# A change to a kernel

A Trainium2 kernel in raw Bass. Each change is traced through the code before it is run; then its result is given, and at the end why.

## The inputs

From the reference program:

~~~python
D_MODEL = 1024
BATCH = 1
SEQ = 256
DEPTH = 1
N_MIXERS = 3
N_LAYERS_A = len(range(0, DEPTH, N_MIXERS))
N_LAYERS_B = len(range(1, DEPTH, N_MIXERS))
N_LAYERS_C = len(range(2, DEPTH, N_MIXERS))
DEEPNORM_ALPHA = (2.0 * DEPTH) ** 0.25
DEEPNORM_BETA = (8.0 * DEPTH) ** -0.25
LN_EPS = 1e-5
A_HEADS = 8
A_HEAD_DIM = D_MODEL // A_HEADS
MOBA_BLOCK = 256
MOBA_TOPK = 3
MOBA_Q_CHUNK = 16
REL_BUCKETS = 32
REL_MAX_DIST = 128
B_GROUPS = 8
B_WIDTH = 2 * D_MODEL
B_CHUNK = 128
C_HEADS = 4
C_KEY_DIM = D_MODEL // 2
C_VAL_DIM = D_MODEL
C_DK = C_KEY_DIM // C_HEADS
C_DV = C_VAL_DIM // C_HEADS
C_GATE_RANK = 16
C_GATE_NORMALIZER = 16.0
C_CHUNK = 64
C_IN_WIDTH = 2 * C_KEY_DIM + 2 * C_VAL_DIM + C_GATE_RANK
N_EXPERTS = 32
TOP_K = 4
D_EXPERT = D_MODEL
SWIGLU_LIMIT = 7.0
SWIGLU_ALPHA = 1.702
MOE_ROW_BLOCK = 128
MIX_WIDTH = D_MODEL
HGRN_WIDTH = MIX_WIDTH // 2
HGRN_HEADS = 4
HGRN_HEAD_DIM = HGRN_WIDTH // HGRN_HEADS
CONV_WIDTH = MIX_WIDTH - HGRN_WIDTH
CONV_K = 3
def setup_inputs(seed=0):
    out = dict(first_inputs(seed))
    for name, value in second_inputs(seed + 1).items():
        if name != "x":
            out[name + "_2"] = value
    return out
def setup_inputs(seed=0):
    import zlib
    import numpy as np
    out = dict(_drawn_inputs(seed))
    spreads = {}
    factors = {'moe_b_gate_up': 8.0, 'moe_b_down': 7.851, 'hgrn_norm_g_2': 2.713}
    for name, (base, spread) in spreads.items():
        noise = np.random.default_rng([zlib.crc32(name.encode()), seed]).standard_normal(out[name].shape)
        drawn = base * np.exp(spread * noise) if base else spread * noise
        out[name] = __import__('jax').numpy.asarray(drawn.astype(out[name].dtype))
    for name, factor in factors.items():
        out[name] = (out[name] * factor).astype(out[name].dtype)
    return out
~~~

## The kernel

This version passes the check below. Parts that the changes do not touch are left out, as marked.

~~~python
from contextlib import ExitStack
import numpy as np
import concourse.bass as bass
from concourse import mybir
P = 128
T, D = 256, 1024
NT = T // P
KC = D // P
H = 8
N_EXP, TOPK, FE = 32, 4, 1024
CAP = 64
EXTRA = T * TOPK // (CAP + 1)
EXTRA_AFTER = 8
RESIDUAL_AT = 24
HG = 4
CB = 4
FF = 2816
FB = FF // P
UPG = FB // 2
# ... lines 20 to 25 left out
SLOT = 4096
SLOTS = 9
PIECES_E = 6
SPLIT_X, SCRATCH, W2_FIRST, SPLIT_FIRST, SPLIT_LAST = 0, 1, 3, 6, 8
W2_PLACES = 6
SPLITS = 3
IN_PIECES = 14
PAIRS = H // 2
IN_PARTS = 3 * PAIRS
HALF = SLOT // 2
A_FIRST, A_PLACES = 1, 10
# ... lines 37 to 43 stand in the diff
                      ("item", EXTRA), ("item64", EXTRA), ("strict", P), ("incl", P), ("own", N_EXP),
                      ("thresholds", 3), ("index", 1)):
    _C[_name] = (_c, _c + _width)
    _c += _width
CONSTS = -(-_c // 8) * 8
def shape_constants():
# ... lines 50 to 68 left out
    for n, m in enumerate(LEVELS):
# ... lines 70 to 78 left out
def build(nc, x, xT, rel_bias, a_w_in, a_w_out, ln_g, ln_b, w_router, b_router, w_gu, b_gu, w_down, b_down,
          w_in2, w_out2, conv_w, ffn_up, ffn_conv, ffn_down, hgrn_g, pre_mix_g, post_mix_g, pre_ffn_g,
# ... lines 81 to 83 left out
    with ExitStack() as ctx:
        def sb(name, shape, start, dt=f32):
            return nc.alloc_sbuf_tensor_at(name, shape, dt, offset=SBUF_BASE + 4 * start)
        def sem(name):
            return ctx.enter_context(nc.semaphore(name))
        f32r = mybir.dt.float32r
        ring = sb("ring", [P, SLOTS * SLOT], 0)
        x_hi, x_lo = (sb(n, [P, KC, T], SPLIT_X * SLOT + j * KC * T, f32r) for j, n in enumerate(("x_hi", "x_lo")))
        w_hi, w_lo = (sb(n, [P, SPLITS, HALF], SPLIT_FIRST * SLOT + j * SPLITS * HALF, f32r)
# ... lines 93 to 97 left out
        vcol = sb("vcol", [P, 164], SLOTS * SLOT + 13720 + CONSTS + 2 * P)
        bank = [ctx.enter_context(nc.psum_tensor(f"bank{b}", [P, 512], f32)) for b in range(8)]
        def const(name, rows=P):
# ... lines 101 to 163 left out
        bgu = at(10240, 2, 512, rows=64)
        bdown = at(11264, D, rows=N_EXP)
        count = at(12288, 1, rows=N_EXP)
        over = at(12289, 3, rows=N_EXP)
        blocks = at(12292, 1, rows=N_EXP)
        span = at(12294, 2)
        span64 = at(12296, 1, rows=N_EXP)
        from_first = at(12300, EXTRA)
        owner = at(12316, EXTRA)
        gatesT = at(12332, T, rows=N_EXP)
        placeT = at(12588, T, rows=N_EXP)
        item_place = at(12844, NT, EXTRA)
        item_gate = at(12876, NT, EXTRA)
        item_exp = at(12908, EXTRA + 1, rows=1).bitcast(i32)
        x2 = at(0, NT, D)
        xn = at(2048, NT, D)
        gc = at(2048, CB, T)
        cm = at(3072, CB, T + 2)
        q2 = at(4112, HG, T)
        lf = at(5136, HG, T)
        k2 = at(6160, HG, T)
        cum = at(7184, HG, T)
        cum2 = at(8208, HG, T)
# ... lines 187 to 193 left out
        def scratch(start, *dims):
            start += SCRATCH * SLOT
            v = ring[:, start:start + int(np.prod(dims))]
            return v.rearrange("p (a b) -> p a b", a=dims[0]) if len(dims) == 2 else v
        zl = scratch(0, HG, T)
        kl = scratch(1024, HG, T)
        ql = scratch(2048, HG, T)
        o_tok = scratch(0, NT, 512)
        att = scratch(3072, 8, P)
# ... lines 203 to 209 stand in the diff
        a32 = at(7696, 2, T)
        up_sb = scratch(5632, 2, 2 * (T + 2))
        cv = scratch(6664, 2, 2 * T)
        sgt = at(10400, 2, T)
        y_out = at(8208, NT, D)
        def a_lo_of(f):
            return a_lo[f // 16][:, f % 16, :]
# ... lines 217 to 221 left out
        hi_ready, lo_ready, piece_used = sem("hi_ready"), sem("lo_ready"), sem("piece_used")
# ... lines 223 to 227 left out
        w2_in = [sem(f"w2_in{s}") for s in range(W2_PLACES)]
# ... lines 229 to 251 left out
                                                    sem("act_ready"))
        actT_ps, actT_ready, selgT_ps, selgT_ready = (sem("actT_ps"), sem("actT_ready"), sem("selgT_ps"),
                                                      sem("selgT_ready"))
        y_ready, prod_ready, moe_done = sem("y_ready"), sem("prod_ready"), sem("moe_done")
        var_ready, rough_ready = sem("var_ready"), sem("rough_ready")
# ... lines 257 to 271 stand in the diff
        cv_ready, cv_tap = sem("cv_ready"), sem("cv_tap")
        down_ps, down_sq, y_done, out_done = sem("down_ps"), sem("down_sq"), sem("y_done"), sem("out_done")
        dve_step, act_step = sem("dve_step"), sem("act_step")
        EXTRA_DVE = dict(sel=1, bias=2, selg=3, hg=4, hu=5, prod=6, act=7)
        EXTRA_ACT = dict(xe=1, xeT=2, sig=3, actT=4, selgT=5, y=6)
        EXTRA_PE = dict(xe=1, xeT=2, gate_up=6, actT=7, selgT=8, down=10, done=11)
# ... lines 278 to 286 left out
                self.n += 1
                ins.then_inc(self.step, 1)
                self.eng.wait_ge(self.step, self.n)
        def row(v, n):
            return v.rearrange("(a n) -> a n", a=1).to_broadcast([P, n])
# ... lines 292 to 305 stand in the diff
        w2_count, seen = {}, [0] * W2_PLACES
        for pos, _, _ in w2_loads:
            seen[pos % W2_PLACES] += 16
            w2_count[pos] = seen[pos % W2_PLACES]
        def a_place(p):
            start = A_FIRST * SLOT + p % A_PLACES * HALF
            return ring[:, start:start + HALF]
# ... lines 313 to 319 stand in the diff
        assert len(pieces) == PIECES
        def place_free(place):
            return max(k for k in range(N_EXP * PIECES_E) if k % SLOTS == place) + 1
        def expert_piece(s):
            if s < 4:
                return w_gu, s * 256, 2
            return w_down, (s - 4) * 512, 4
        def like(buffer, p):
            v = buffer[:, p % SPLITS, :]
            if p == OUT1 + SPLITS:
                v = (x_hi if buffer is w_hi else x_lo).rearrange("p c n -> p (c n)")
            if p >= DOWN or OUT1 <= p < IN2:
# ... lines 332 to 338 stand in the diff
            for j in range(2):
                part = slice(j * HALF // 2, (j + 1) * HALF // 2)
                sp.dma_start(at(0, 2 * D)[:, part], xT[:, part]).then_inc(xb_in if j else xa_in, 16)
                sp.dma_start(a_place(0)[:, part], a_w_in[0, :, part]).then_inc(attn_w[0] if j else first_in, 16)
            for p in range(1, 8):
                sp.dma_start(a_place(p), a_w_in[p, :, :]).then_inc(attn_w[p % 8], 16)
                if p == 1:
                    sp.dma_start(cst[:, :], consts[:, :]).then_inc(rest_in, 16)
            sp.wait_ge(xT_lo, 2)
            sp.dma_start(x_tok, x.rearrange("(t p) d -> p t d", p=P)).then_inc(x_in, 16)
            for p in range(8, IN_PARTS):
                sp.wait_ge(lo_ready, max(p - 7, p - A_PLACES + 1))
                sp.dma_start(a_place(p), a_w_in[p, :, :]).then_inc(attn_w[p % 8], 16)
            def a_free(s):
                return min(2 * (s - A_FIRST) + 2, IN_PARTS) if s != A_FIRST else IN_PARTS
            for g in range(2):
                sp.wait_ge(lo_ready, a_free(A_OUT[g]))
                sp.dma_start(slot(A_OUT[g], 4), a_w_out[g * 512:(g + 1) * 512, :].rearrange("(c p) n -> p c n", p=P)
                             ).then_inc(a_out_in[g], 16)
            def load_piece(n):
                src, row0, a = expert_piece(n % PIECES_E)
                sp.dma_start(slot(n % SLOTS, a),
                             src[n // PIECES_E, row0:row0 + a * P, :].rearrange("(p c) n -> p c n", p=P)
                             ).then_inc(ring_in[n % SLOTS], 16)
            for n in (4, 5, A_FIRST):
                sp.wait_ge(lo_ready, a_free(n))
                load_piece(n)
            for g in range(2):
                sp.wait_ge(lo_ready, OUT1 + 2 * g + 2)
                load_piece(A_OUT[g])
            sp.wait_ge(out_ps, NT)
# ... lines 370 to 373 left out
            for n in range(SLOTS, first_late):
                sp.wait_ge(piece_done, n - SLOTS + 1)
                load_piece(n)
            sp.wait_ge(items_ready, 1)
            n_extra = sp.value_load(item_exp[0:1, EXTRA:EXTRA + 1], min_val=0, max_val=EXTRA)
            with sp.Fori(0, EXTRA) as i:
                with sp.If(i < n_extra):
                    e = sp.value_load(item_exp[0:1, bass.ds(i, 1)], min_val=0, max_val=N_EXP - 1)
                    sp.wait_ge(extra_pe, extra_item(i))
                    for s in range(PIECES_E):
                        src, row0, a = expert_piece(s)
                        sp.dma_start(slot((first_late + s) % SLOTS, a),
                                     src[bass.ds(e, 1), row0:row0 + a * P, :].rearrange("o (p c) n -> p (o c) n", p=P)
                                     ).then_inc(extra_in, 16)
            sp.wait_ge(extra_pe, extra_item(n_extra) - 1)
            for n in range(first_late, N_EXP * PIECES_E):
                sp.wait_ge(piece_done, n - SLOTS + 1)
                load_piece(n)
# ... lines 392 to 408 stand in the diff
                sp.wait_ge(y_done, n + 1)
                sp.dma_start(out[t * P:(t + 1) * P, cols], y_out[:, t, cols]).then_inc(out_done, 16)
            sp.wait_ge(out_done, 16 * 2 * NT)
        @block.gpsimd
        def _(pool):
# ... lines 414 to 419 left out
            for start, rows, src in ((4, 8, pre_mix_g), (12, 8, pre_ffn_g)):
                pool.dma_start(vrow_b[start:start + rows, :], src.rearrange("(c p) -> c p", p=P)).then_inc(vrow_in, 16)
# ... lines 422 to 456 left out
        def _(pe):
            mm = pe.matmul
            def turn(dst, src, rows=P):
                return pe.transpose(dst, src, ident[0:rows, 0:rows])
            def product(p, dst, tokens_stationary=False, fresh=0):
                pe.wait_ge(*((first_lo, 1) if p == 0 else (lo_ready, p + 1)))
                hi, lo = (v[:, p % SPLITS, :].rearrange("p (c n) -> p c n", c=KC) for v in (w_hi, w_lo))
                for j in range(2):
                    part = slice(j * P, (j + 1) * P)
                    for c in range(KC):
                        if p == 0 and j == 0 and c == KC // 2:
                            pe.wait_ge(xT_lo, 2)
                            pe.wait_ge(lo_ready, 1)
                        if fresh and j == 0:
                            pe.wait_ge(hT_hi, fresh * KC - KC + c + 1)
                            pe.wait_ge(hT_lo, fresh * KC - KC + c + 1)
                        for n, (w, a) in enumerate(((hi, x_hi), (hi, x_lo), (lo, x_hi))):
                            lhs, rhs = (a[:, c, part], w[:, c, :]) if tokens_stationary else (w[:, c, part], a[:, c, :])
# ... lines 475 to 507 left out
            for r in range(IN_PARTS):
                j, part = r // 3, r % 3
                if r >= 3:
                    pe.wait_ge(*((proj_dve, j) if part == 1 else (proj_act, 2 * j - (part == 0))))
                for half, last in enumerate(product(IN1 + r, bank[4 + part], part == 2)):
                    if half:
                        last.then_inc(proj_ps, 1)
                    elif r == 0:
                        pe.wait_ge(rel_in, 48)
                        mm(bank[7][0:H, :], relb_sb, bucket_sb, start=True, stop=True).then_inc(rel_ps, 1)
# ... lines 518 to 546 left out
            def out_part(q, t):
                pe.wait_ge(lo_ready, OUT1 + q + 1)
                for h in (2 * q, 2 * q + 1):
                    hi, lo = (like(v, OUT1 + q)[:, h % 2, :] for v in (w_hi, w_lo))
                    a_hi, a_lo = (v[:, h, t * P:(t + 1) * P] for v in (o_hi, o_lo))
# ... lines 552 to 596 left out
            mm(bank[0][:, N_EXP:2 * N_EXP], before, chosen[:, 1, :], start=False, stop=True).then_inc(rank_ps, 1)
# ... lines 598 to 610 left out
            def add_bias():
                for half in range(2):
                    for q in range(2):
                        rows = slice(q * 32, q * 32 + 32)
# ... lines 615 to 633 left out
            def scatter(t, first=False):
                for half in range(2):
                    rows = slice(half * 64, half * 64 + 64)
# ... lines 637 to 651 left out
            for i in range(N_EXP):
# ... lines 653 to 700 left out
                if i == 0:
                    pe.sem_inc(extra_pe, 1)
                    pe.wait_ge(blocks_ready, 1)
                    mm(bank[4][:, 2:3], const("strict", N_EXP), blocks, start=True, stop=True)
                    mm(bank[4][:, 3:4], const("incl", N_EXP), blocks, start=True, stop=True).then_inc(span_ps, 1)
# ... lines 706 to 763 left out
            for r in range(8):
                if r < 4:
                    pe.wait_ge(hT_lo, min(KC, 2 * r + 2))
                for last in product(IN2 + r, bank[r], r >= 4, fresh=r == 0):
                    pass
                last.then_inc(r2_ps, 1)
            def level(n):
                if n == 0:
                    pe.wait_ge(k_ready, 2)
# ... lines 773 to 778 left out
                for b in range(2):
                    for j in range(4):
                        h, t = 2 * b + j // 2, j % 2
                        last = mm(bank[6 + b][:, j * P:(j + 1) * P], ks[:, h, t * P:(t + 1) * P],
# ... lines 783 to 785 left out
            for r in range(8, 14):
                pe.wait_ge(*((lfm_ready, 2), (q_ready, 2), (v_ready, 2))[(r - 8) // 2])
                for j, last in enumerate(product(IN2 + r, bank[r - 8])):
                    if j == 1:
                        last.then_inc(r2_ps, 1)
# ... lines 791 to 795 left out
            pe.wait_ge(gc_ready, 2)
            for h in range(HG):
                last = mm(bank[2][:, h * P:(h + 1) * P], kl[:, h, 0:P], ql[:, h, P:T], start=True, stop=True)
            last.then_inc(lv_ps, 1)
            pe.wait_ge(lv_ready, len(LEVELS) + 2)
            pe.wait_ge(gb_ready, 2)
            pe.wait_ge(v_ready, 2)
            for h in range(HG):
                mm(bank[0][:, h * P:(h + 1) * P], att[:, 2 * h, :], v2[:, 0, h * P:(h + 1) * P], start=True, stop=True)
                mm(bank[1][:, h * P:(h + 1) * P], att[:, 2 * h + 1, :], v2[:, 1, h * P:(h + 1) * P],
                   start=True, stop=False)
# ... lines 807 to 823 stand in the diff
                    for t in range(NT):
                        h = 2 * g + j
# ... lines 826 to 835 stand in the diff
            turn_tokens(xn, lambda t: (xn_ready, NT + t + 1), hT_ps)
            for f in range(FB):
                if f >= 2:
                    pe.wait_ge(up_ready, f - 1)
                for last in product(UP + f, bank[4 + f % 2], fresh=2 * (f == 0)):
                    pass
                last.then_inc(up_ps, 1)
            def down(c, t, g):
                n = (DOWN + c // 2) % SPLITS
                hi, lo = (v[:, n, (c % 2) * D + g * 512:(c % 2) * D + (g + 1) * 512] for v in (w_hi, w_lo))
                part = slice(t * P, (t + 1) * P)
                a, b = a_hi[:, c, part], a_lo_of(c)[:, part]
                for k, (x, w) in enumerate(((a, hi), (a, lo), (b, hi))):
                    last = mm(bank[2 * t + g][:, :], x, w, start=c == 0 and k == 0, stop=c == FB - 1 and k == 2)
                return last
            together = FB // 2 - SPLITS
            for p in range(together):
                pe.wait_ge(lo_ready, DOWN + p + 1)
# ... lines 854 to 859 left out
            for t in range(NT):
                for g in range(2):
                    for p in range(together, FB // 2):
                        pe.wait_ge(lo_ready, DOWN + p + 1)
# ... lines 864 to 868 left out
        def _(act):
            link = Link(act, act_step)
            copy = nc.scalar.copy
            activate = nc.scalar.activation
            log_exp = "natural_log_exp_and_others"
            nc.scalar.preload_act_table_set(log_exp)
            def rough_root(n):
                c, k = roots[n]
                act.wait_ge(var_ready, n + 1)
                link(activate(inv_root[:, c:c + k], variance[:, c:c + k], ACT.Ln, scale=1.0 / summed[n]))
                activate(inv_root[:, c:c + k], inv_root[:, c:c + k], ACT.Exp, scale=-0.5).then_inc(rough_ready, 1)
            def split_hi(p):
                act.wait_ge(pieces[p][0], pieces[p][1])
                if SPLITS <= p < OUT1 + SPLITS:
                    act.wait_ge(proj_ps, p - SPLITS + 1)
                elif p == OUT1 + SPLITS:
                    act.wait_ge(proj_ps, IN_PARTS)
                elif IN2 <= p < IN2 + SPLITS:
                    act.wait_ge(piece_done, place_free(SPLIT_LAST))
                elif IN2 + SPLITS <= p < UP + SPLITS:
                    act.wait_ge(r2_ps, p - IN2 - SPLITS + 1)
                elif UP + SPLITS <= p < DOWN + SPLITS:
                    act.wait_ge(up_ps, p - UP - SPLITS + 1)
                elif p >= DOWN + SPLITS:
                    act.wait_ge(piece_used, p - DOWN - SPLITS + 1)
                copy(like(w_hi, p), pieces[p][2]).then_inc(hi_ready, 1)
            def evict_hi(first, gain):
                for c in range(KC):
                    if c % 2 == 0:
                        act.wait_ge(hT_ps, first + c // 2 + 1)
                    activate(x_hi[:, c, :], bank[c // 2][:, c % 2 * T:(c % 2 + 1) * T], ACT.Copy,
                             scale=vcol[:, gain + c:gain + c + 1]).then_inc(hT_hi, 1)
            def split_first(j):
                act.wait_ge(attn_w[0] if j else first_in, 16)
                chunks = slice(j * KC // 2, (j + 1) * KC // 2)
                copy(like(w_hi, 0)[:, chunks, :], pieces[0][2][:, chunks, :]
                     ).then_inc(*((hi_ready, 1) if j else (first_hi, 1)))
            for j in range(2):
                act.wait_ge(xb_in if j else xa_in, 16)
                chunks = slice(j * KC // 2, (j + 1) * KC // 2)
                copy(x_hi[:, chunks, :], x_feat[:, chunks, :]).then_inc(xT_hi, 1)
                split_first(j)
            split_hi(IN1 + 1)
            split_hi(IN1 + 2)
            def exps(h):
# ... lines 914 to 917 left out
                activate(p[:, 0:P], s[:, 0:P], ACT.Exp, bias=neg_max[:, h, 0:1], accum_out=prob_sum[:, h, 0:1])
                activate(p[:, P:3 * P], s[:, P:3 * P], ACT.Exp, bias=neg_max[:, h, 1:2],
                         accum_out=prob_sum[:, h, 1:2]).then_inc(exp_ready, 1)
            def take_probs(h):
# ... lines 922 to 924 left out
                copy(probT[:, h % 2, :], bank[2 + h % 2][:, 0:3 * P]).then_inc(pt_ready, 1)
            def take_values(j):
                act.wait_ge(o_ps, j + 1)
                copy(o_hi[:, 2 * j:2 * j + 2, :], bank[7][:, :].rearrange("p (h n) -> p h n", h=2)).then_inc(o_half, 1)
            for r in range(IN_PARTS):
                j, part = r // 3, r % 3
                act.wait_ge(proj_ps, r + 1)
                src = bank[4 + part][:, :].rearrange("p (c n) -> p c n", c=2)
                if part == 0:
                    activate(qT[:, 2 * j:2 * j + 2, :], src, ACT.Copy, scale=float(P) ** -0.5).then_inc(proj_act, 1)
                if part == 2:
                    copy(v_tok[:, :, j * 256:(j + 1) * 256], src).then_inc(proj_act, 1)
# ... lines 937 to 971 left out
            copy(xe, bank[2][:, :]).then_inc(xe_ready, 1)
            act.wait_ge(xeT_ps, 1)
            copy(xe_rows, bank[2][:, :]).then_inc(xeT_ready, 1)
            for i in range(N_EXP):
                act.wait_ge(hg_ready, i + 1)
                activate(sig, hg, ACT.Sigmoid, scale=SWI_ALPHA).then_inc(sig_ready, 1)
                pause = i == EXTRA_AFTER
                if i + 1 < N_EXP and not pause:
                    act.wait_ge(xe_ps, i + 2)
                    copy(xe, bank[2][:, :]).then_inc(xe_ready, 1)
                act.wait_ge(actT_ps, i + 1)
                copy(act_rows, bank[3][:, :]).then_inc(actT_ready, 1)
                if i + 1 < N_EXP and not pause:
                    act.wait_ge(xeT_ps, i + 2)
                    copy(xe_rows, bank[2][:, :]).then_inc(xeT_ready, 1)
                act.wait_ge(selgT_ps, i + 1)
                copy(gate_rows, bank[0][:, 0:T]).then_inc(selgT_ready, 1)
                act.wait_ge(piece_done, PIECES_E * (i + 1))
                copy(y_item, bank[3][:, :]).then_inc(y_ready, 1)
                if pause:
                    act.wait_ge(items_ready, 1)
                    n_extra = act.value_load(item_exp[0:1, EXTRA:EXTRA + 1], min_val=0, max_val=EXTRA)
                    with act.Fori(0, EXTRA) as k:
                        with act.If(k < n_extra):
                            act.wait_ge(extra_pe, step_of(EXTRA_PE, k, "xe") + EXTRA_FROM)
                            copy(xe, bank[2][:, :]).then_inc(extra_act, 1)
                            act.wait_ge(extra_pe, step_of(EXTRA_PE, k, "xeT") + EXTRA_FROM)
                            copy(xe_rows, bank[2][:, :]).then_inc(extra_act, 1)
                            act.wait_ge(extra_dve, step_of(EXTRA_DVE, k, "hg"))
                            activate(sig, hg, ACT.Sigmoid, scale=SWI_ALPHA).then_inc(extra_act, 1)
                            act.wait_ge(extra_pe, step_of(EXTRA_PE, k, "actT") + EXTRA_FROM)
                            copy(act_rows, bank[3][:, :]).then_inc(extra_act, 1)
                            act.wait_ge(extra_pe, step_of(EXTRA_PE, k, "selgT") + EXTRA_FROM)
                            copy(gate_rows, bank[0][:, 0:T]).then_inc(extra_act, 1)
                            act.wait_ge(extra_pe, step_of(EXTRA_PE, k, "down") + EXTRA_FROM)
                            copy(y_item, bank[3][:, :]).then_inc(extra_act, 1)
                    act.wait_ge(xe_ps, i + 2)
                    copy(xe, bank[2][:, :]).then_inc(xe_ready, 1)
                    act.wait_ge(xeT_ps, i + 2)
                    copy(xe_rows, bank[2][:, :]).then_inc(xeT_ready, 1)
# ... lines 1012 to 1014 left out
            split_hi(IN2)
            rough_root(2)
            rough_root(3)
            split_hi(IN2 + 1)
            for t in range(NT):
                act.wait_ge(x2_ready, t + 1)
                activate(squares_at(t * D, D), x2[:, t, :], ACT.Square, accum_out=ss[:, t:t + 1]).then_inc(x_sq, 1)
                rough_root(4 + t)
            evict_hi(0, 132)
            split_hi(IN2 + 2)
            for b in range(2):
# ... lines 1026 to 1033 stand in the diff
                act.wait_ge(lfm_ready, b + 1)
                z = k2[:, 2 * b:2 * b + 2, :]
                activate(z, z, ACT.Exp).then_inc(k_ready, 1)
            for b in range(2):
                split_hi(IN2 + 5 + b)
                act.wait_ge(r2_ps, 2 + b + 1)
                activate(kl[:, 2 * b:2 * b + 2, :].rearrange("p c n -> p (c n)"), bank[2 + b][:, :], ACT.Sigmoid
# ... lines 1041 to 1043 left out
            for b in range(2):
                split_hi(IN2 + 7 + b)
                act.wait_ge(r2_ps, 4 + b + 1)
                copy(v2[:, :, b * 256:(b + 1) * 256], both_tiles(4 + b)).then_inc(v_ready, 1)
            for b in range(2):
                split_hi(IN2 + 9 + b)
                act.wait_ge(r2_ps, 6 + b + 1)
                activate(sg2[:, :, b * 256:(b + 1) * 256], both_tiles(6 + b), ACT.Sigmoid).then_inc(g_sig, 1)
            def decay(n):
                act.wait_ge(dec_ready, n + 1)
                activate(zl, zl, ACT.Exp).then_inc(z_ready, 1)
            def take(r, b, dst, done):
                act.wait_ge(r2_ps, r + 1)
                copy(dst[:, 2 * (b % 2):2 * (b % 2) + 2, :].rearrange("p c n -> p (c n)"), bank[b][:, :]
                     ).then_inc(done, 1)
            nc.scalar.preload_act_table_set(log_exp)
            decay(0)
            for b in range(2):
                split_hi(IN2 + 11 + b)
                take(8 + b, b, gb, gb_ready)
            decay(1)
            split_hi(IN2 + 13)
# ... lines 1066 to 1075 stand in the diff
                    last = activate(kl[:, h, t * P:(t + 1) * P], bank[t][:, h * P:(h + 1) * P], ACT.Square,
# ... lines 1077 to 1094 stand in the diff
                act.wait_ge(x3_ready, 2 * t + 2)
# ... lines 1096 to 1101 stand in the diff
                activate(sgt[:, f % 2, :], cv[:, f % 2, 0:T], ACT.Silu).then_inc(up_sig, 1)
            def split_a_hi(f):
                act.wait_ge(a_ready, f + 1)
                copy(a_hi[:, f, :], a32[:, f % 2, :]).then_inc(a_hi_ready, 1)
            for f in range(FB):
                act.wait_ge(up_ps, f + 1)
                split_hi(UP + f + SPLITS)
# ... lines 1109 to 1111 left out
                for g in range(2):
                    col = 2 * 2 * FB + g * FB + f
                    last = activate(cv[:, f % 2, g * T:(g + 1) * T], bank[4 + f % 2][:, g * T:(g + 1) * T], ACT.Copy,
                                    scale=vcol[:, col:col + 1])
                last.then_inc(cv_tap, 1)
                copy(u[:, :, 2:T + 2], bank[4 + f % 2][:, :].rearrange("p (g n) -> p g n", g=2)
# ... lines 1118 to 1122 left out
            sigmoid_gate(FB - 1)
            split_a_hi(FB - 2)
            split_hi(DOWN + SPLITS)
            split_a_hi(FB - 1)
            for p in range(SPLITS + 1, FB // 2):
                split_hi(DOWN + p)
            nc.scalar.preload_act_table_set(log_exp)
            for t in range(NT):
                squares_of(t, (2 * t, 2 * t + 1), down_ps, lambda start, size: scratch(5632 + start, size), down_sq)
                rough_root(11 + t)
        @block.vector
        def _(dve):
            link = Link(dve, dve_step)
            tt, ts, stt = dve.tensor_tensor, dve.tensor_scalar, dve.scalar_tensor_tensor
            def split_lo(p):
                dve.wait_ge(hi_ready, p + 1)
                tt(like(w_lo, p), pieces[p][2], like(w_hi, p).bitcast(f32), ALU.subtract).then_inc(lo_ready, 1)
            def evict_lo(first, gain):
                for c in range(KC):
                    if c % 2 == 0:
                        dve.wait_ge(hT_hi, first + c + 2)
                    stt(x_lo[:, c, :], bank[c // 2][:, c % 2 * T:(c % 2 + 1) * T], vcol[:, gain + c:gain + c + 1],
                        x_hi[:, c, :].bitcast(f32), ALU.mult, ALU.subtract).then_inc(hT_lo, 1)
            def split_first(j):
                dve.wait_ge(*((hi_ready, 1) if j else (first_hi, 1)))
                chunks = slice(j * KC // 2, (j + 1) * KC // 2)
                tt(like(w_lo, 0)[:, chunks, :], pieces[0][2][:, chunks, :], like(w_hi, 0)[:, chunks, :].bitcast(f32),
                   ALU.subtract).then_inc(*((lo_ready, 1) if j else (first_lo, 1)))
            for j in range(2):
                dve.wait_ge(xT_hi, j + 1)
                chunks = slice(j * KC // 2, (j + 1) * KC // 2)
                tt(x_lo[:, chunks, :], x_feat[:, chunks, :], x_hi[:, chunks, :].bitcast(f32), ALU.subtract).then_inc(xT_lo, 1)
                split_first(j)
            dve.wait_ge(rel_ps, 1)
            tt(rel_tab, bank[7][0:H, :], behind_sb, ALU.add).then_inc(rel_ready, 1)
# ... lines 1158 to 1160 left out
            dve.tensor_copy(vcol[:, :], bank[7][:, 0:164]).then_inc(vcol_ready, 1)
# ... lines 1162 to 1173 left out
            def take_values(j):
                dve.wait_ge(o_half, j + 1)
                tt(o_lo[:, 2 * j:2 * j + 2, :], bank[7][:, :].rearrange("p (h n) -> p h n", h=2),
                   o_hi[:, 2 * j:2 * j + 2, :].bitcast(f32), ALU.subtract).then_inc(o_ready, 1)
            for r in range(IN_PARTS):
                j, part = r // 3, r % 3
# ... lines 1180 to 1188 left out
                if r == 2 or part == 1 and j:
                    first = 0 if r == 2 else 2 * j
# ... lines 1191 to 1196 left out
            def root_of(n, src, scale, eps):
                c, k = roots[n]
                ts(variance[:, c:c + k], src, scale, eps, ALU.mult, ALU.add).then_inc(var_ready, 1)
# ... lines 1200 to 1216 left out
            for t in range(NT):
# ... lines 1218 to 1232 left out
                stt(h1[:, t, :], h1[:, t, :], r, row_b, ALU.mult, ALU.add).then_inc(h1_ready, 1)
# ... lines 1234 to 1279 left out
            for i in range(N_EXP):
# ... lines 1281 to 1289 left out
                if i == 1:
# ... lines 1291 to 1296 left out
                    stt(owner, const("item"), span[:, 1:2], from_first, ALU.is_lt, ALU.mult).then_inc(owner_ready, 1)
# ... lines 1298 to 1316 left out
                stt(hu, hu, 1.0, hg, ALU.add, ALU.mult).then_inc(prod_ready, 1)
                dve.wait_ge(prod_ready, i + 1)
                dve.wait_ge(sig_ready, i + 1)
                tt(act_e.rearrange("p c n -> p (c n)"), hu, sig, ALU.mult).then_inc(act_ready, 1)
                if pause:
                    dve.wait_ge(selgT_ps, i + 1)
                    n_extra = dve.value_load(item_exp[0:1, EXTRA:EXTRA + 1], min_val=0, max_val=EXTRA)
                    with dve.Fori(0, EXTRA) as k:
                        with dve.If(k < n_extra):
# ... lines 1326 to 1340 left out
                            stt(hu, hu, 1.0, hg, ALU.add, ALU.mult).then_inc(extra_dve, 1)
                            dve.wait_ge(extra_dve, step_of(EXTRA_DVE, k, "prod"))
                            dve.wait_ge(extra_act, step_of(EXTRA_ACT, k, "sig"))
                            tt(act_e.rearrange("p c n -> p (c n)"), hu, sig, ALU.mult).then_inc(extra_dve, 1)
# ... lines 1345 to 1356 left out
            for t in range(NT):
# ... lines 1358 to 1366 left out
                stt(x2[:, t, :], x2[:, t, :], r, row_b, ALU.mult, ALU.add).then_inc(x2_ready, 1)
# ... lines 1368 to 1381 left out
            for b in range(2):
# ... lines 1383 to 1387 left out
                tt(k2[:, cols, :].rearrange("p c n -> p (c n)"), dst, bank[b][:, :], ALU.subtract
                   ).then_inc(lfm_ready, 1)
# ... lines 1390 to 1397 left out
            def decays(n):
# ... lines 1399 to 1402 left out
                tt(dst[:, :, m:2 * m], src[:, :, m:2 * m], mid, ALU.subtract).then_inc(dec_ready, 1)
# ... lines 1404 to 1412 left out
            split_lo(IN2 + 9)
            for b in range(2):
                dve.wait_ge(g_sig, b + 1)
                half = sg2[:, :, b * 256:(b + 1) * 256]
                tt(half, half, bank[6 + b][:, :].rearrange("p (t n) -> p t n", t=NT), ALU.mult).then_inc(g_ready, 1)
                split_lo(IN2 + 10 + b)
            split_lo(IN2 + 12)
# ... lines 1420 to 1428 left out
            def decayed(n):
                m = LEVELS[n]
                dve.wait_ge(z_ready, n + 1)
                tt(squares(kl, n)[:, :, 0:m], squares(k2, n)[:, :, 0:m], squares(zl, n)[:, :, 0:m], ALU.mult)
                tt(squares(ql, n)[:, :, m:2 * m], squares(q2, n)[:, :, m:2 * m], squares(zl, n)[:, :, m:2 * m],
                   ALU.mult).then_inc(ql_ready, 1)
                dve.wait_ge(ql_ready, n + 1)
            for n in range(len(LEVELS)):
# ... lines 1437 to 1441 left out
                else:
                    link(tt(zl[:, :, 0:P], cum2[:, :, P - 1:P].to_broadcast([P, HG, P]), cum2[:, :, 0:P],
                            ALU.subtract))
                    dve.tensor_copy(zl[:, :, P:T], cum2[:, :, P:T]).then_inc(dec_ready, 1)
                keep(n)
                if n in (1, 3):
                    split_lo(IN2 + 13 + n // 2)
            n = len(LEVELS)
            dve.wait_ge(lv_ps, 2 * n + 2)
            dve.wait_ge(z_ready, n + 1)
# ... lines 1452 to 1457 stand in the diff
                dve.wait_ge(r2_ps, 12 + b + 1)
                cols = slice(2 * b, 2 * b + 2)
                link(tt(cm[:, cols, 2:T + 2], gc[:, cols, :], bank[4 + b][:, :].rearrange("p (c n) -> p c n", c=2),
                        ALU.mult))
            dve.wait_ge(lv_ps, 2 * n + 3)
            dve.tensor_copy(att2.rearrange("p h n -> p (h n)"), bank[2][:, :]).then_inc(lv_ready, 1)
            dve.wait_ge(gb_ready, 2)
            for j in range(3):
                for c in range(CB):
                    w = vcol[:, 148 + j * CB + c:149 + j * CB + c]
                    if j == 0:
                        last = ts(gc[:, c, :], cm[:, c, 0:T], w, None, ALU.mult)
# ... lines 1470 to 1477 stand in the diff
            for t in range(NT):
                for h in range(HG):
                    cols = slice(h * P, (h + 1) * P)
# ... lines 1481 to 1486 stand in the diff
                    dve.wait_ge(done, 2 * t + g + 1)
                    if g:
                        c = roots[n][0]
                        ts(variance[:, c:c + 1], ss2[:, 2 * t:2 * t + 1], ss2[:, 2 * t + 1:2 * t + 2], D * RMS_EPS,
                           ALU.add, ALU.add).then_inc(var_ready, 1)
                    last = tt(dst[:, t, cols], bank[banks[g]][:, :], gain[:, cols], ALU.mult)
                link(last)
# ... lines 1494 to 1500 stand in the diff
                dve.wait_ge(x_sq, NT + t + 1)
                c = roots[8 + 2 * t][0]
                ts(variance[:, c:c + 1], ss2[:, 4 + t:5 + t], D * RMS_EPS, None, ALU.add).then_inc(var_ready, 1)
# ... lines 1504 to 1509 stand in the diff
                link(dve.memset(u[:, :, 0:2], 0.0))
            def split_a_lo(f):
                dve.wait_ge(a_hi_ready, f + 1)
                tt(a_lo_of(f), a32[:, f % 2, :], a_hi[:, f, :].bitcast(f32), ALU.subtract).then_inc(a_lo_ready, 1)
            for f in range(FB):
                if f >= 3:
                    split_a_lo(f - 3)
                split_lo(UP + f + SPLITS)
# ... lines 1518 to 1521 left out
                for j in range(2):
                    for g in range(2):
                        col = j * 2 * FB + g * FB + f
                        last = stt(y[:, g, :], u[:, g, j:j + T], vcol[:, col:col + 1], y[:, g, :], ALU.mult, ALU.add)
# ... lines 1526 to 1528 left out
            split_a_lo(FB - 3)
            split_a_lo(FB - 2)
            split_lo(DOWN + SPLITS)
            split_a_lo(FB - 1)
            for p in range(SPLITS + 1, FB // 2):
                split_lo(DOWN + p)
# ... lines 1535 to 1541 left out
def by_feature(x):
    return np.ascontiguousarray(x.T.reshape(KC, P, T).transpose(1, 0, 2).reshape(P, KC * T))
def by_piece(w):
    return np.ascontiguousarray(w[0].reshape(KC, P, IN_PIECES, 256).transpose(2, 1, 0, 3).reshape(IN_PIECES, P, HALF))
def by_gate(w):
    parts = w[0].reshape(KC, P, 2, FB, P).transpose(3, 1, 0, 2, 4)
    return np.ascontiguousarray(parts.reshape(FB, P, HALF))
# ... lines 1549 to 1552 left out
def kernel(**inputs):
# ... lines 1554 to 1557 left out
    for name in _USED:
# ... lines 1559 to 1561 left out
        args.append(ap if name in _WHOLE else ap[0])
        if name == "x":
            arrays["in_x_by_feature"] = by_feature(a[0])
            args.append(nc.dram_tensor("in_x_by_feature", (P, KC * T), mybir.dt.float32, kind="ExternalInput").ap())
    for name, a in zip(("consts", "levels", "buckets", "behind"), shape_constants()):
        arrays[f"in_{name}"] = a
        args.append(nc.dram_tensor(f"in_{name}", a.shape, mybir.dt.float32, kind="ExternalInput").ap())
    args.append(nc.dram_tensor("rel_rows", (H, 2 * T), mybir.dt.float32, kind="Internal").ap())
    args.append(nc.dram_tensor("out", (1, T, D), mybir.dt.float32, kind="ExternalOutput").ap()[0])
# ... lines 1571 to 1573 left out
~~~

## The check

Each version is built for the chip and then run in the instruction-level simulator with its race detector on. The run must end, and the outputs must be finite and agree with the reference within bounds. A version can fail by a data race, a semaphore race, a deadlock, NaN or inf, wrong values, a read of memory that it has not written, or a refusal by the build. The simulator fills memory that was never written with NaN and refuses most reads of bytes that still belong to an earlier tile.

## Change 1, to the kernel above

~~~diff
--- before.py
+++ after.py
@@ -37,7 +37,10 @@
 A_OUT = (2, 3)
 SBUF_BASE = 16640
 IN1, OUT1, IN2 = 0, IN_PARTS, IN_PARTS + PAIRS
-UP, DOWN, PIECES = IN2 + IN_PIECES, IN2 + IN_PIECES + FB, IN2 + IN_PIECES + FB + FB // 2
+OUT2 = IN2 + IN_PIECES
+OUT_PIECES = 4
+UP = OUT2 + OUT_PIECES
+DOWN, PIECES = UP + FB, UP + FB + FB // 2
 _C = {}
 _c = 0
 for _name, _width in (("ident", P), ("flip", P), ("before", P), ("ones", P), ("slot", P), ("expert", N_EXP),
@@ -203,7 +206,6 @@
         att2 = scratch(4096, HG, P)
         lev = scratch(4608, 1 + len(LEVELS), P)
         gb = scratch(5632, CB, T)
-        mixT = scratch(6656, HG, T)
         x3 = at(4112, NT, D)
         a_hi = sb("a_hi", [P, FB, T], SCRATCH * SLOT, f32r)
         a_lo = [sb(n, [P, k, T], SLOTS * SLOT + start, f32r) for n, k, start in (("a_lo0", 16, 0), ("a_lo1", FB - 16, 6160))]
@@ -257,15 +259,15 @@
         x2_ready, xn_ready = sem("x2_ready"), sem("xn_ready")
         hT_ps, hT_hi, hT_lo = sem("hT_ps"), sem("hT_hi"), sem("hT_lo")
         r2_ps = sem("r2_ps")
-        f_abs, lf_ready, lfm_ready, k_ready = sem("f_abs"), sem("lf_ready"), sem("lfm_ready"), sem("k_ready")
+        lfm_ready, k_ready = sem("lfm_ready"), sem("k_ready")
         f_log = sem("f_log")
         q_sig, q_ready, g_sig, g_ready, v_ready = (sem("q_sig"), sem("q_ready"), sem("g_sig"), sem("g_ready"),
                                                    sem("v_ready"))
-        gb_ready, gc_ready, ch_read, conv_ready = sem("gb_ready"), sem("gc_ready"), sem("ch_read"), sem("conv_ready")
+        gb_ready, gc_ready, conv_ready = sem("gb_ready"), sem("gc_ready"), sem("conv_ready")
         dec_ready, z_ready, ql_ready = sem("dec_ready"), sem("z_ready"), sem("ql_ready")
         lv_ps, lv_ready, o2_ps, o2_sq, o2_ready = (sem("lv_ps"), sem("lv_ready"), sem("o2_ps"), sem("o2_sq"),
                                                    sem("o2_ready"))
-        mT_ps, mT_ready, mix_ps, mix_sq, x3_ready = (sem("mT_ps"), sem("mT_ready"), sem("mix_ps"), sem("mix_sq"),
+        mT_ps, gb_hi, gb_lo, mT_hi, mT_lo, mix_ps, mix_sq, x3_ready = (sem("mT_ps"), sem("gb_hi"), sem("gb_lo"), sem("mT_hi"), sem("mT_lo"), sem("mix_ps"), sem("mix_sq"),
                                                      sem("x3_ready"))
         x_sq, up_ps, up_ready, up_sig, a_ready = (sem("x_sq"), sem("up_ps"), sem("up_ready"), sem("up_sig"),
                                                   sem("a_ready"))
@@ -292,14 +294,14 @@
         def w2_place(pos, size=HALF):
             start = W2_FIRST * SLOT + pos % W2_PLACES * HALF
             return ring[:, start:start + size]
-        OUT2_POS, UP_POS = IN_PIECES, IN_PIECES + 4
+        OUT2_POS, UP_POS = IN_PIECES, IN_PIECES + OUT_PIECES
         DOWN_POS = UP_POS + FB
         IN2_ORDER = (2, 3, 0, 1) + tuple(range(4, IN_PIECES))
         w2_loads = [(k, w2_place(k), w_in2[p, :, :]) for k, p in enumerate(IN2_ORDER)]
-        for g in range(2):
-            pos = OUT2_POS + 2 * g
-            w2_loads.append((pos, w2_place(pos, SLOT).rearrange("p (c n) -> p c n", c=KC),
-                             w_out2[:, g * 512:(g + 1) * 512].rearrange("(c p) n -> p c n", p=P)))
+        for k in range(OUT_PIECES):
+            rows = slice(512 * (1 - k // 2), 512 * (1 - k // 2) + 512)
+            w2_loads.append((OUT2_POS + k, w2_place(OUT2_POS + k).rearrange("p (c n) -> p c n", c=4),
+                             w_out2[rows, k % 2 * 512:(k % 2 + 1) * 512].rearrange("(c p) n -> p c n", p=P)))
         w2_loads += [(UP_POS + f, w2_place(UP_POS + f), ffn_up[f, :, :]) for f in range(FB)]
         w2_loads += [(DOWN_POS + q, w2_place(DOWN_POS + q).rearrange("p (c n) -> p c n", c=2),
                       ffn_down[q * 256:(q + 1) * 256, :].rearrange("(c p) n -> p c n", p=P)) for q in range(FB // 2)]
@@ -313,7 +315,7 @@
         pieces = [(attn_w[p % 8], 16 * (p // 8 + 1), a_place(p).rearrange("p (c n) -> p c n", c=KC)) for p in range(IN_PARTS)]
         for p in range(PAIRS):
             pieces.append((a_out_in[p // 2], 16, slot(A_OUT[p // 2], 4)[:, 2 * (p % 2):2 * (p % 2) + 2, :]))
-        for start, total, inner in ((0, IN_PIECES, dict(c=KC)), (UP_POS, FB, dict(c=KC, g=2)), (DOWN_POS, FB // 2, dict(c=2))):
+        for start, total, inner in ((0, IN_PIECES, dict(c=KC)), (OUT2_POS, OUT_PIECES, dict(c=4)), (UP_POS, FB, dict(c=KC, g=2)), (DOWN_POS, FB // 2, dict(c=2))):
             for pos in range(start, start + total):
                 form = "p (c g n) -> p c g n" if len(inner) == 2 else "p (c n) -> p c n"
                 pieces.append((w2_in[pos % W2_PLACES], w2_count[pos], w2_place(pos).rearrange(form, **inner)))
@@ -332,7 +334,7 @@
                 return v.rearrange("p (c n) -> p c n", c=2)
             if p >= UP:
                 return v.rearrange("p (c g n) -> p c g n", c=KC, g=2)
-            return v.rearrange("p (c n) -> p c n", c=KC)
+            return v.rearrange("p (c n) -> p c n", c=4 if p >= OUT2 else KC)
         block = ctx.enter_context(nc.Block())
         @block.sync
         def _(sp):
@@ -392,17 +394,12 @@
             def wait_used(pos):
                 if pos < 0:
                     sp.wait_ge(piece_done, place_free(W2_FIRST + pos % W2_PLACES // 2))
-                elif pos < OUT2_POS:
+                elif pos < UP_POS:
                     sp.wait_ge(lo_ready, IN2 + pos + 1)
-                elif pos < UP_POS:
-                    sp.wait_ge(mix_ps, 3 + (pos - OUT2_POS) // 2)
                 else:
                     sp.wait_ge(lo_ready, UP + pos - UP_POS + 1)
             for pos, dst, src in w2_loads:
-                if OUT2_POS <= pos < UP_POS:
-                    wait_used(pos + 1 - W2_PLACES)
-                else:
-                    wait_used(pos - W2_PLACES)
+                wait_used(pos - W2_PLACES)
                 sp.dma_start(dst, src).then_inc(w2_in[pos % W2_PLACES], 16)
             for n in range(2 * NT):
                 t, cols = n // 2, slice(n % 2 * 512, (n % 2 + 1) * 512)
@@ -807,17 +804,21 @@
                 last = mm(bank[1][:, h * P:(h + 1) * P], att2[:, h, :], v2[:, 0, h * P:(h + 1) * P],
                           start=False, stop=True)
             last.then_inc(o2_ps, 1)
-            def mix(t, g, chunks):
-                w = w2_place(OUT2_POS + 2 * g, SLOT).rearrange("p (c n) -> p c n", c=KC)
-                for c in chunks:
-                    lhs = mixT[:, c, t * P:(t + 1) * P] if c < HG else gb[:, c - HG, t * P:(t + 1) * P]
-                    last = mm(bank[2 + 2 * t + g][:, :], lhs, w[:, c, :], start=c == HG, stop=c == HG - 1)
+            def mix(t, k):
+                g, first = k % 2, 4 * (1 - k // 2)
+                hi, lo = (like(v, OUT2 + k) for v in (w_hi, w_lo))
+                part = slice(t * P, (t + 1) * P)
+                for c in range(4):
+                    if k == 0 and t == 0:
+                        pe.wait_ge(gb_lo, c + 1)
+                    a_hi, a_lo = (v[:, first + c, part] for v in (x_hi, x_lo))
+                    for n, (a, w) in enumerate(((a_hi, hi), (a_hi, lo), (a_lo, hi))):
+                        last = mm(bank[2 + 2 * t + g][:, :], a, w[:, c, :], start=k < 2 and c == 0 and n == 0,
+                                  stop=k >= 2 and c == 3 and n == 2)
                 return last
-            pe.wait_ge(conv_ready, CB)
-            for g in range(2):
-                pe.wait_ge(w2_in[(OUT2_POS + 2 * g) % W2_PLACES], w2_count[OUT2_POS + 2 * g])
-                for t in range(NT):
-                    mix(t, g, range(HG, KC))
+            pe.wait_ge(lo_ready, OUT2 + 1)
+            mix(0, 0)
+            mix(1, 0).then_inc(r2_ps, 1)
             pe.wait_ge(o2_ready, 1)
             for g in range(2):
                 for j in range(2):
@@ -826,10 +827,16 @@
                         last = turn(bank[6 + g][:, j * T + t * P:j * T + (t + 1) * P],
                                     o_tok[:, t, h * P:(h + 1) * P])
                 last.then_inc(mT_ps, 1)
-            pe.wait_ge(mT_ready, 4)
+            pe.wait_ge(lo_ready, OUT2 + 2)
+            mix(0, 1)
+            mix(1, 1).then_inc(r2_ps, 1)
+            pe.wait_ge(mT_lo, HG)
             for t in range(NT):
                 for g in range(2):
-                    mix(t, g, range(HG)).then_inc(mix_ps, 1)
+                    pe.wait_ge(lo_ready, OUT2 + 3 + g)
+                    mix(t, 2 + g).then_inc(mix_ps, 1)
+                    if t:
+                        pe.sem_inc(r2_ps, 1)
             repeat(6, 6)
             pe.wait_ge(x3_ready, 2 * NT)
             repeat(6, 3)
@@ -1026,8 +1033,7 @@
                 split_hi(IN2 + 3 + b)
                 act.wait_ge(r2_ps, b + 1)
                 z = zl[:, 2 * b:2 * b + 2, :].rearrange("p c n -> p (c n)")
-                activate(z, bank[b][:, :], ACT.Abs).then_inc(f_abs, 1)
-                act.wait_ge(f_abs, b + 1)
+                link(activate(z, bank[b][:, :], ACT.Abs))
                 link(activate(z, z, ACT.Exp, scale=-1.0))
                 activate(z, z, ACT.Ln, bias=1.0).then_inc(f_log, 1)
             for b in range(2):
@@ -1066,10 +1072,15 @@
             take(10, 2, gc, gc_ready)
             decay(2)
             decay(3)
-            split_hi(UP)
+            split_hi(OUT2)
             take(11, 3, gc, gc_ready)
             for n in range(4, len(LEVELS) + 1):
                 decay(n)
+            split_hi(OUT2 + 1)
+            act.wait_ge(r2_ps, IN_PIECES)
+            for c in range(CB):
+                act.wait_ge(conv_ready, c + 1)
+                copy(x_hi[:, HG + c, :], gb[:, c, :]).then_inc(gb_hi, 1)
             act.wait_ge(o2_ps, 1)
             for t in range(NT):
                 for h in range(HG):
@@ -1077,18 +1088,20 @@
                                     accum_out=ss[:, 2 + t * HG + h:3 + t * HG + h])
             last.then_inc(o2_sq, 1)
             rough_root(6)
+            split_hi(OUT2 + 2)
             for g in range(2):
                 act.wait_ge(mT_ps, g + 1)
                 for j in range(2):
                     h = 2 * g + j
-                    activate(mixT[:, h, :], bank[6 + g][:, j * T:(j + 1) * T], ACT.Copy,
-                             scale=vcol[:, 160 + h:161 + h]).then_inc(mT_ready, 1)
+                    activate(x_hi[:, h, :], bank[6 + g][:, j * T:(j + 1) * T], ACT.Copy,
+                             scale=vcol[:, 160 + h:161 + h]).then_inc(mT_hi, 1)
+            split_hi(OUT2 + 3)
             def squares_of(t, banks, ps, junk, done):
                 for g, b in enumerate(banks):
                     n = 2 * t + g
                     act.wait_ge(ps, n + 1)
                     activate(junk(n * 512, 512), bank[b][:, :], ACT.Square, accum_out=ss2[:, n:n + 1]).then_inc(done, 1)
-            split_hi(UP + 1)
+            split_hi(UP)
             for t in range(NT):
                 squares_of(t, (2 + 2 * t, 3 + 2 * t), mix_ps, squares_at, mix_sq)
                 rough_root(7 + 2 * t)
@@ -1096,6 +1109,7 @@
                 activate(squares_at(2 * D + t * D, D), x3[:, t, :], ACT.Square, accum_out=ss2[:, 4 + t:5 + t]).then_inc(x_sq, 1)
                 rough_root(8 + 2 * t)
             evict_hi(4, 140)
+            split_hi(UP + 1)
             split_hi(UP + 2)
             def sigmoid_gate(f):
                 act.wait_ge(cv_ready, f + 1)
@@ -1452,6 +1466,7 @@
             tt(kl[:, :, 0:P], k2[:, :, 0:P], zl[:, :, 0:P], ALU.mult)
             tt(ql[:, :, P:T], q2[:, :, P:T], zl[:, :, P:T], ALU.mult).then_inc(ql_ready, 1)
             keep(n)
+            split_lo(OUT2 + 1)
             link(dve.memset(cm[:, :, 0:2], 0.0))
             dve.wait_ge(gc_ready, 2)
             for b in range(2):
@@ -1470,8 +1485,13 @@
                     else:
                         last = stt(gc[:, c, :], cm[:, c, j:j + T], w, gc[:, c, :], ALU.mult, ALU.add)
                 link(last)
-            for c in range(CB):
-                tt(gb[:, c, :], gb[:, c, :], gc[:, c, :], ALU.mult).then_inc(conv_ready, 1)
+            for c in range(CB + 1):
+                if c < CB:
+                    tt(gb[:, c, :], gb[:, c, :], gc[:, c, :], ALU.mult).then_inc(conv_ready, 1)
+                if c:
+                    dve.wait_ge(gb_hi, c)
+                    tt(x_lo[:, HG + c - 1, :], gb[:, c - 1, :], x_hi[:, HG + c - 1, :].bitcast(f32), ALU.subtract
+                       ).then_inc(gb_lo, 1)
             dve.wait_ge(o2_sq, 1)
             dve.wait_ge(g_ready, 2)
             r = root(6, ss[:, 2:10], 1.0 / P, RMS_EPS)
@@ -1481,6 +1501,12 @@
                     last = stt(o_tok[:, t, cols], bank[t][:, cols], r[:, t * HG + h:t * HG + h + 1],
                                sg2[:, t, cols], ALU.mult, ALU.mult)
             last.then_inc(o2_ready, 1)
+            split_lo(OUT2 + 2)
+            for h in range(HG):
+                dve.wait_ge(mT_hi, 2 * (h // 2) + 2)
+                stt(x_lo[:, h, :], bank[6 + h // 2][:, h % 2 * T:(h % 2 + 1) * T], vcol[:, 160 + h:161 + h],
+                    x_hi[:, h, :].bitcast(f32), ALU.mult, ALU.subtract).then_inc(mT_lo, 1)
+            split_lo(OUT2 + 3)
             def rms_residual(n, t, done, banks, gain, base, dst, ready):
                 halves = [slice(g * 512, (g + 1) * 512) for g in range(2)]
                 for g, cols in enumerate(halves):
@@ -1494,7 +1520,7 @@
                 r = refine(n)
                 for cols in halves:
                     stt(dst[:, t, cols], dst[:, t, cols], r, base[:, t, cols], ALU.mult, ALU.add).then_inc(ready, 1)
-            split_lo(UP + 1)
+            split_lo(UP)
             dve.wait_ge(post_in, 32)
             for t in range(NT):
                 rms_residual(7 + 2 * t, t, mix_sq, (2 + 2 * t, 3 + 2 * t), post_g, x2, x3, x3_ready)
@@ -1504,6 +1530,7 @@
                 r = refine(8 + 2 * t)
                 ts(xn[:, t, :], x3[:, t, :], r, None, ALU.mult).then_inc(xn_ready, 1)
             evict_lo(KC, 140)
+            split_lo(UP + 1)
             split_lo(UP + 2)
             for b in range(2):
                 u = up_sb[:, b, :].rearrange("p (g n) -> p g n", g=2)
~~~

### Trace

1. Diff, hunk by hunk.
   - Constants: `OUT2 = 30`, `OUT_PIECES = 4`, `UP = 34`, `DOWN = 56`, `PIECES = 67`.
   - `mixT` goes (scratch 6656..7680).
   - Semaphores: `f_abs`, `lf_ready`, `ch_read`, `mT_ready` go; `gb_hi`, `gb_lo`, `mT_hi`, `mT_lo` come.
   - `w2_loads`: four half-size loads of `w_out2` at positions 14..17.
   - `pieces` gets four entries with c=4, and `like` gives c=4 for p in 30..33.
   - SP: `wait_used` uses `lo_ready` throughout.
   - PE: `mix(t, k)` makes three f32r products per chunk into banks 2..5. `r2_ps` gains four increments, two of them by `pe.sem_inc`.
   - ACT: Abs goes through `link`; new `split_hi` places; gb and mT high parts go into `x_hi`.
   - DVE: matching `split_lo` places; low parts go into `x_lo`.

2. Does the piece list match? 12 + 4 + 14 + 4 + 22 + 11 = 67, and `assert len(pieces) == PIECES` holds. A c=4 view of 2048 is [128, 4, 512], the same in `like`, `pieces` and the DMA destination.

3. Are weight rows paired with the right activations? k=0: rows 512..1024, columns 0..512, and `first = 4`, so chunks 4..7. k=1: the same rows, columns 512..1024. k=2,3: rows 0..512 and `first = 0`. gb goes to `x_hi[:, HG + c]` and mT to `x_hi[:, h]`, as the old `c - HG` indexing had it. The start flag comes at k<2, c=0, n=0 and stop at k>=2, c=3, n=2. Each (t, g) has its own bank 2+2t+g: (0,0) is 2, (1,0) is 4, (0,1) is 3, (1,1) is 5. No second start clears an open group.

4. Ring places. Positions 14, 15, 16, 17, 18 take places 2, 3, 4, 5, 0. Position 14 waits `wait_used(8)`, so `lo_ready >= 25`; position 20 waits for 14, `lo_ready >= 31`, which is `split_lo(30)`; position 23 waits for 17, `lo_ready >= 34`; position 24 waits for 18, `lo_ready >= 35`. Each refill follows the DVE split, which follows the ACT split of that place. `w2_count` is formed from the list itself, so its multiples of 16 follow.

5. Order of splits, since `lo_ready` is counted. On DVE the unchanged `split_lo(IN2 + 13 + n // 2)` gives 29 at n=1 and 30 at n=3. Then 31 after `keep(n)`, 32 after `o2_ready`, 33, 34 before `rms_residual`, 35 and 36 after `evict_lo`. ACT has 29, 30, 31, 32, 33, 34, then 35, 36 after `evict_hi`. In the loop p runs 37..58. No index is skipped.

6. Reuse of the three split buffers. `split_hi(p)` for 19 <= p < 37 waits `r2_ps >= p - 18`.
   - p=30 waits 12: product r=11 used that buffer. p=31 waits 13, p=32 waits 14.
   - p=33 (buffer 0) waits 15: `mix(1, 0).then_inc(r2_ps, 1)`, the last reader of piece 30.
   - p=34 (buffer 1) waits 16: `mix(1, 1)`, the last reader of piece 31.
   - p=35 and 36 wait 17 and 18, which come from `pe.sem_inc` after mix(1,2) and mix(1,3).

   PSUM, the Trainium skill's page on the partial sum buffer, warns that an increment on a sequencer instruction does not mean the earlier matmul has finished. Does 35 then overwrite buffer 2 too soon? `split_hi(UP + 1)` stands after `squares_of(1, ...)`, which waits `mix_ps >= 4`, attached to the last mix matmul. That wait closes 35 and 36.

7. The same warning applied to p=34: could a sequencer increment stand in for that of mix(1,1)? `split_hi(UP)` comes before any `mix_ps` wait. Before the first `sem_inc`, PE passes `mT_lo >= 4`, `lo_ready >= 33` and `>= 34`; `split_hi(33)` needed only `r2_ps >= 15`. So no printed wait forces mix(1,1) complete before `sem_inc`. Between them lie mix(0,2), mix(0,3) and mix(1,2), 36 matmuls that complete in order. The queue is 64 deep, so on paper the window exists if the increment is sequencer-only. How `pe.sem_inc` is lowered is not printed. In practice 34 is reached when mix(1,1) ends. This stays a possible semaphore race, not a certain one.

8. Overwriting `x_hi`/`x_lo`. ACT waits `r2_ps, IN_PIECES` (14), the end of the last IN2 product, then `conv_ready c + 1`, then writes chunk 4+c. DVE waits `gb_hi, c` and writes the low part: c=1 handles chunk 4, c=4 handles chunk 7. The gb written by DVE returns to DVE through ACT's wait, so the read-after-write is fenced. PE waits `gb_lo, c + 1` per chunk at k=0, t=0; later calls follow it. Chunks 0..3 sit behind `mT_lo, HG`. `evict_hi(4, 140)` overwrites `x_hi` after `hT_ps`, whose transposes follow all mix matmuls in PE order.

9. PSUM. `conv_ready` no longer guards PE. Banks 4 and 5 were read by the DVE `cm` products; `gb_lo >= 1` comes later on DVE, so it orders them. Bank 2 was read by `att2`, also earlier on DVE; bank 3 by `take(11, 3)`, before `gc_ready`. Banks 6 and 7: DVE waits `mT_hi` 2 for bank 6 and 4 for bank 7, so ACT has left the bank. `repeat(6, 6)` comes after `mT_lo >= 4`; its body is left out. Each `stt` has one PSUM tensor input, and its output is in SBUF.

10. Deadlock, walked by wait. DVE at `split_lo(31)` needs `split_hi(31)`, which follows decays 4..last; DVE has issued every `dec_ready` and waited the last `z_ready`. It needs `r2_ps >= 13`, product r=12, on lo pieces and `v_ready`, all earlier; levels left out in lines 791 to 795 have their last `ql_ready` and `keep` behind them. ACT waits conv_ready 1, DVE issues it before its first `gb_hi` wait, and c=1 is issued before `gb_hi >= 1`. ACT then takes `o2_ps`, issued by PE before the mix. mT: `o2_ready`, turns, `mT_ps`, `mT_hi`; `split_hi(33)` needs mix(1,0), issued before the turns. PE waits 33 and 34 on splits needing only 14 and 15. No cycle.

11. Memory and removed names. gb is now read by ACT and DVE only; `up_sb` overlays it (scratch 5632), and its memset follows on DVE after the `gb_hi` waits. ACT writes `u` after its own gb copies and `up_ps`. `link(activate(... Abs))` keeps the Abs-to-Exp wait, and the bank read still precedes `f_log`. Whether a left-out line names `f_abs`, `lf_ready` or `ch_read` cannot be seen. The semaphore total is unchanged, four for four.

12. Values: dropping only lo·lo follows the split scheme used elsewhere. `down` uses `(DOWN + c // 2) % SPLITS`, so the shift from 52 to 56 is followed.

13. Weighing: nothing certain was found. The riskiest new access is ACT overwriting `x_hi[:, HG + c, :]`, closed by `act.wait_ge(r2_ps, IN_PIECES)`. The remaining doubt is `pe.sem_inc(r2_ps, 1)` beside the wait for 16, a semaphore race if the detector takes it as unordered. The forecast is a pass.

Verdict before the run: it passes the check (chance of passing: 72 in 100).

### Result

The version failed with a semaphore race.

~~~text
SemaphoreRace: PE (I-5469) increments semaphore 214:r2_ps from 16 to 17 and is not ordered after Activation (I-7682)'s wait for it >= 16, which can be met by PE (I-5428) (incremented it to 16) and also by this update: on hardware the wait may pass after either.
~~~

## Trying a fix

Step 7 found this: ACT's wait for `r2_ps` >= 16 in `split_hi(UP)` counts mix(1,1)'s increment, and `pe.sem_inc(r2_ps, 1)`, 16 to 17, follows neither. Pieces 35 and 36 need completion counts; the matmul-attached `mix_ps`, 3 and 4, supplies them.

~~~diff
--- before.py
+++ after.py
@@ -836,6 +836,4 @@
                     pe.wait_ge(lo_ready, OUT2 + 3 + g)
                     mix(t, 2 + g).then_inc(mix_ps, 1)
-                    if t:
-                        pe.sem_inc(r2_ps, 1)
             repeat(6, 6)
             pe.wait_ge(x3_ready, 2 * NT)
@@ -893,5 +891,7 @@
                 elif IN2 <= p < IN2 + SPLITS:
                     act.wait_ge(piece_done, place_free(SPLIT_LAST))
-                elif IN2 + SPLITS <= p < UP + SPLITS:
+                elif UP < p < UP + SPLITS:
+                    act.wait_ge(mix_ps, p - UP + 2)
+                elif IN2 + SPLITS <= p <= UP:
                     act.wait_ge(r2_ps, p - IN2 - SPLITS + 1)
                 elif UP + SPLITS <= p < DOWN + SPLITS:
~~~

`r2_ps` now ends at 16, with every increment from the four mix calls on a matmul. Piece 35 waits `mix_ps` 3, mix(1,2), and piece 36 waits 4, mix(1,3): the last readers of buffers 2 and 0. ACT has already passed `mix_ps` 4 there, so no new blocking arises. A left-out wait for `r2_ps` above 16 would hang, which is unlikely; a second race hidden behind the first remains the larger risk. Chance of passing: 83 in 100.

The patched version passed the check.

The run confirms that without the two `pe.sem_inc(r2_ps, 1)` calls no race is reported; the patched version was not run on a chip. The patch cures the fault and gives up no overlap and no part of the change, since ACT has already waited for `mix_ps` at 4 before piece 35. That no left-out line waits for `r2_ps` above 16 was a guess, which the completed run bears out. Neither hunk was tested alone. The patch text's "four mix calls" is inexact: of the eight calls to `mix`, only mix(1,0) and mix(1,1) raise `r2_ps` in the patched code.

## Why change 1 failed

The deciding rule is in the message. The Trainium skill's PSUM page gives the cause: semaphore ops run on the sequencer, which waits only for earlier instructions to be dispatched. Before the change, each printed increment of `r2_ps` was attached to a product's last matmul, so a count meant completion. By that page a chip could overwrite weights still being read; the check reports the missing order, not such an overwrite.

The trace in hindsight. Step 7 found the race: "So no printed wait forces mix(1,1) complete before `sem_inc`". It then set the finding aside with "In practice 34 is reached when mix(1,1) ends", a timing guess that no wait supports. It also left the lowering of `pe.sem_inc` open, though the Trainium skill's PSUM page names semaphore ops as sequencer-only.

Its count of 36 matmuls is right, but the report rests on order alone and needs no queue depth: the wait for 16 and the missing order were enough to forecast the semaphore race. Step 13 weighed the same point as a mere doubt and chose a pass.

Step 6 is right that `mix_ps >= 4` already stood before `split_hi(UP + 1)`. So the two `sem_inc` calls guarded nothing: they only made the counts 17 and 18 reachable, and should have raised suspicion. Step 1 overstates a point that did not decide the run: `wait_used` still waits for `piece_done` where `pos < 0`, so it does not use `lo_ready` throughout.

To carry over. When an increment is added to a semaphore, check every wait for a lower count: unless the new increment is ordered after that wait, or after the increments that the wait counted, it may stand in for one of them. Program order alone does not put a standalone `sem_inc` after the completion of an earlier matmul on the same engine.
